# A change to a kernel

A Trainium2 kernel in raw Bass. Each change is traced through the code before it is run; then its result is given, and at the end why.

## The inputs

From the reference program:

~~~python
D_MODEL = 1024
BATCH = 1
SEQ = 256
DEPTH = 1
N_META = 16
ATTN_HEADS = 4
ATTN_HEAD_DIM = 64
ATTN_VALUE_DIM = 2 * ATTN_HEAD_DIM
ATTN_WIDTH = ATTN_HEADS * ATTN_VALUE_DIM
CONV_WIDTH = D_MODEL - ATTN_WIDTH
CONV_K = 3
MIX_WIDTH = ATTN_WIDTH + CONV_WIDTH
IN_PROJ_WIDTH = 3 * ATTN_WIDTH + 3 * CONV_WIDTH
N_EXPERTS = 16
EC_CAPACITY_FACTOR = 2
D_FF_EXPERT = 2 * D_MODEL
ROPE_THETA = 10000.0
Q_BLOCK = 128
NORM_EPS = 1e-6
N_BRANCHES = 4
BRANCH_WIDTH = 512
D_FF = 4 * D_MODEL
DN_HEADS = 4
DN_HEAD_DIM = 128
DN_CONV = 4
DN_CHUNK = 64
MLA_HEADS = 4
MLA_Q_RANK = 256
MLA_KV_RANK = 128
MLA_NOPE = 128
MLA_ROPE = 64
MLA_V = 128
MLA_QK_DIM = MLA_NOPE + MLA_ROPE
SG_GROUPS = 4
SG_GROUP_DIM = 128
SG_CHUNK = 128
FOX_HEADS = 4
FOX_HEAD_DIM = 128
D_IN = sum(IN_SPLITS)
_drawn_inputs = setup_inputs
def setup_inputs(seed=0):
    out = dict(first_inputs(seed))
    for name, value in second_inputs(seed + 1).items():
        if name != "x":
            out[name + "_2"] = value
    return out
def setup_inputs(seed=0):
    import zlib
    import numpy as np
    out = dict(_drawn_inputs(seed))
    spreads = {}
    factors = {'lambda_q1': 8.0,
     'attn_subln_g': 3.729,
     'ffn_norm_g': 3.964,
     'mla_q_norm_g_2': 6.351,
     'mla_kv_norm_g_2': 3.432,
     'mla_qk_q_g_2': 6.075,
     'mla_qk_k_g_2': 6.016,
     'fox_q_norm_g_2': 4.181,
     'fox_k_norm_g_2': 4.613,
     'dn_out_norm_g_2': 3.466,
     'sg_v_norm_g_2': 4.938,
     'sg_b_s_2': 3.411}
    for name, (base, spread) in spreads.items():
        noise = np.random.default_rng([zlib.crc32(name.encode()), seed]).standard_normal(out[name].shape)
        drawn = base * np.exp(spread * noise) if base else spread * noise
        out[name] = __import__('jax').numpy.asarray(drawn.astype(out[name].dtype))
    for name, factor in factors.items():
        out[name] = (out[name] * factor).astype(out[name].dtype)
    return out
~~~

## The kernel

This version passes the check below. Parts that the changes do not touch are left out, as marked.

~~~python
from contextlib import ExitStack
from itertools import cycle
import numpy as np
import concourse.bass as bass
from concourse import mybir
F32 = mybir.dt.float32
F32R = mybir.dt.float32r
I32 = mybir.dt.int32
ALU = mybir.AluOpType
ACT = mybir.ActivationFunctionType
AX = mybir.AxisListType.X
P = 128
D = 1024
L = 272
NM = 16
NE = 16
CAP = 34
EPS = 1e-6
# ... lines 19 to 24 stand in the diff
W_N1, W_CONV, W_DT, W_ALOG, W_OUTG, W_QN, W_KVN, W_QG, W_KG = 0, 8, 56, 60, 64, 65, 67, 68, 260
W_SGB, W_FQ, W_FK, W_FB, W_QGC, W_KGC, W_SGG = 452, 456, 457, 458, 462, 463, 470
NW2 = 982
TWO_PI = 6.283185307179586
C1 = 6.28125
C2 = float(np.float32(0.0019350051879882812))
C3 = TWO_PI - C1 - C2
V_MIXG, V_CONV, V_SUB, V_LAM, V_WR = 0, 8, 20, 21, 277
# ... lines 33 to 48 left out
def constants():
    c = np.zeros((P, NCST), np.float32)
    c[:, C_ID:C_ID + 128] = np.eye(P)
    c[:, C_ONE:C_ONE + 128] = 1.0
    for m in range(P):
        if m % 64 < 32:
            c[m + 32, C_ROT + m] = -1.0
        else:
            c[m - 32, C_ROT + m] = 1.0
    inv = (np.float32(10000.0) ** (-np.arange(0, 64, 2, dtype=np.float32) / np.float32(64))).astype(np.float32)
# ... lines 59 to 65 stand in the diff
    j, i = np.arange(P)[:, None], np.arange(P)[None, :]
    k[:, K_TRIC:K_TRIC + 128] = (j <= i) & (j // 64 == i // 64)
    k[:, K_TRI:K_TRI + 128] = j <= i
    k[:, K_ONE:K_ONE + 128] = 1.0
    k[:, K_BLK:K_BLK + 128] = j // 64 == i // 64
    k[:64, K_SEL:K_SEL + 128] = 1.0
    k[64:, K_SEL + 128:K_SEL + 256] = 1.0
    for n in range(6):
        s = 1 << n
        k[:, K_LEV + 128 * n:K_LEV + 128 * n + 128] = (i // s % 2 == 1) & (j // s == i // s - 1)
    k[:, K_MB + 128:K_MB + 256] = np.where(i <= j, 0.0, -1e30)
    k[:, K_INV:K_INV + 32] = (np.float32(10000.0) ** (-np.arange(0, 64, 2, dtype=np.float32) / np.float32(64)))[None, :]
# ... lines 78 to 88 left out
    def mark(self, name, *event, by=1):
        self.count[name] = self.count.get(name, 0) + by
        if not self.final:
            assert event not in self.value, event
        self.value[event] = (name, self.count[name])
        return self.sem(name), by
    def at(self, *event):
        if not self.final:
            return None, 0
        name, n = self.value[event]
        return self.sem(name), n
    def now(self, name):
        return self.sem(name), self.count.get(name, 0)
# ... lines 102 to 104 left out
    def wait_ge(self, sem, value):
        if sem is not None and self.reached.get(sem.name, 0) < value:
            self.e.wait_ge(sem, value)
            self.reached[sem.name] = value
class Rehearsal:
    def then_inc(self, sem, by):
        return self
# ... lines 112 to 116 left out
    def wait_ge(self, sem, value):
        return self
# ... lines 119 to 124 left out
        before, self.held[bank] = self.held.get(bank), tile
        self.where[tile] = bank
        return before
    def of(self, *tile):
        return self.where.get(tile, 0)
def bc(ap, axis, n):
    a = ap.unsqueeze(axis)
    shape = list(a.shape)
    shape[axis] = n
    return a.broadcast_to(shape)
# ... lines 135 to 138 left out
        def sb(name, col, cols, dt=F32):
            return nc.alloc_sbuf_tensor_at("sb_" + name, [P, cols], dt, offset=base + 4 * col)[:, :]
        self.cst = cst = sb("cst", 0, NCST)
        self.vec = vec = sb("vec", 992, 416)
        self.gbc = sb("gbc", 1408, 1024)
        hx = 2432
        self.H = sb("H", hx, 3072).rearrange("p (t d) -> p t d", t=3)
# ... lines 146 to 151 left out
        self.ident = cst[:, C_ID:C_ID + 128]
# ... lines 153 to 157 left out
        self.wr = vec[:, V_WR:V_WR + 128].rearrange("p (k c) -> p k c", k=8)
# ... lines 159 to 165 left out
        self.ss, self.rs, self.mhalf = small(4), small(4), small(16)
# ... lines 167 to 171 left out
        self.rt, self.m8 = small(12), small(8)
# ... lines 173 to 185 left out
        at = [ring0]
# ... lines 187 to 194 left out
        at[0] = ring0 + 2048 * (WH_SLOT + 2)
# ... lines 196 to 207 left out
        at[0] = mix0
        self.qraw, self.t1, self.t2 = take("qraw", 2 * L, 2), take("t1", 2 * L, 2), take("t2", 2 * L, 2)
        at[0] = ar0
        self.XN = take("XN", 3072, 3)
# ... lines 212 to 222 left out
        at[0] = ar0
        self.XG = take("XG", 8 * 576, 8)
        self.S = sb("S", at[0], 2 * NE * CAP, F32R).rearrange("p (a b c) -> p a b c", a=2, b=NE)
        at[0] += 2 * NE * CAP
        self.GA, self.GT = take("GA", 256, 2), take("GT", 256, 2)
        at[0] = ar0 + 6272
# ... lines 229 to 232 left out
        self.lg, self.af, self.ps = take("lg", 48, 3), take("af", 48, 3), take("ps", 48, 3)
        assert at[0] <= nc_top
        hi = sb("XNhi", xn0, 2048, F32R).rearrange("p (t c) -> p t c", t=2)
        lo = [sb("XNlo0", xn0 + 2048, 1024, F32R), sb("XNlo1", hx + 2048, 1024, F32R)]
        self.XNp = [[hi[:, ti, :] for ti in range(2)], lo]
        at[0] = ring0
# ... lines 239 to 248 left out
        self.raw = [sb(f"raw{r}", raw0 + 1024 * r, 1024) for r in range(RAW)]
        at[0] = raw0 + 1024 * RAW
        KW = take("KW", NK2 + NW2)
        self.KW, self.KT, self.VW = KW, KW[:, 0:NK2], KW[:, NK2:NK2 + NW2]
        at[0] = ring0 + 2048 * WP_SLOT
# ... lines 254 to 312 left out
        at[0] = big0
# ... lines 314 to 320 left out
        at[0] = big0 + 16384 + 4 * 256
# ... lines 322 to 328 left out
        w, hi, lo = (v.rearrange("p (k c) -> p k c", k=8) for v in (self.ring[i], self.wh[j % 5], self.ring_lo[i]))
# ... lines 330 to 333 left out
        at = (0, 2048, 2048, 0)[i] + m * 256
# ... lines 335 to 349 left out
def pe_program(pe, m, sig, banks):
    e, at, mark = pe.e, sig.at, sig.mark
    PS, ident = m.PS, m.ident
    def room(bank, *tile):
        before = banks.put(bank, *tile)
# ... lines 355 to 358 left out
    for ti, (c0, n) in enumerate(TT):
        for half in range(2):
# ... lines 361 to 365 left out
            ins.then_inc(*mark("pe_turn", "in", "hnT1", ti, half))
# ... lines 367 to 370 left out
    def proj(tile, bank, j):
        b = room(bank, *tile)
        hi = m.first_piece(j)[1]
# ... lines 374 to 376 left out
        hi, lo = first(j)
        for k in range(8):
            e.matmul(PS[:, b, 0:L], lo[:, k, :], m.hnp[0][:, k, :], start=False, stop=False)
        for ti in range(3):
            for half in range(2):
                pe.wait_ge(*at("hn lo", ti, half))
# ... lines 383 to 390 left out
    for ti in range(3):
        for half in range(2):
            pe.wait_ge(*at("hn hi", ti, half))
# ... lines 394 to 397 left out
    for ti, (c0, n) in enumerate(TT):
# ... lines 399 to 413 left out
    def scores(u):
        ti, h = divmod(u, 4)
        c0, n = TT[ti]
        for i in range(2):
# ... lines 418 to 421 left out
            rows = slice(64 * i, 64 * i + 64)
            e.matmul(PS[0:n, b, 0:L], m.qT[rows, h, c0:c0 + n], m.kT[rows, h, :], start=True, stop=True).then_inc(*mark("pe_attn", "in", "s", u, i))
    def turn_probs(u):
        ti, h = divmod(u, 4)
# ... lines 426 to 431 left out
    def values(u):
        ti, h = divmod(u, 4)
# ... lines 434 to 438 left out
        for kt, (k0, kn) in enumerate(TT):
# ... lines 440 to 442 left out
    def turn_out(ti):
        c0, n = TT[ti]
        b = room(5 if ti < 2 else 4, "oT", ti)
        pe.wait_ge(*at("o normed", ti))
        for h in range(4):
            ins = e.transpose(PS[:, b, h * 128:h * 128 + n], m.O[0:n, ti, h * 128:h * 128 + 128], ident[0:n, 0:n])
# ... lines 449 to 462 left out
    def out_tile(ti, db, bank):
        c0, n = TT[ti]
        b = room(bank, "wo", ti, db)
        for m4 in range(4):
            pe.wait_ge(*at("out", "conv", 3 * m4 + 2))
        pe.wait_ge(*at("out", "oT", ti))
        for c in range(8):
            pe.wait_ge(*at("w", 12 + c // 2))
            w = m.ring[ring_slot(12 + c // 2)]
# ... lines 472 to 485 stand in the diff
    turn_out(2)
    c0, n = TT[2]
    b = room(5, "wo2")
    pe.wait_ge(*at("out", "oT", 2))
    for c in range(4):
        for g in range(4):
            ch, db = 4 * (g % 2) + c, g // 2
            w = m.ring[ring_slot(12 + ch // 2)]
            o = (ch % 2) * 1024 + db * 512
# ... lines 495 to 515 stand in the diff
        pe.wait_ge(*at("aff", ti))
        ins = e.transpose(PS[0:16, b, c0:c0 + n], m.af[0:n, ti, :], ident[0:n, 0:n])
    ins.then_inc(*mark("pe_out", "in", "affT"))
    b = room(7, "ranksT")
    pe.wait_ge(*at("ranks"))
    for ti, (c0, n) in enumerate(TT[:2]):
        ins = e.transpose(PS[0:n, b, ti * 16:ti * 16 + 16], m.aT[0:16, c0:c0 + n], ident[0:16, 0:16])
    ins.then_inc(*mark("pe_out", "in", "ranksT"))
    misc = cycle((5, 6, 7))
    def gather(c):
        for half in range(2):
            b = room((4, 6)[c % 2] + half, "xg", c, half)
            for ti in range(2):
                pe.wait_ge(*at("xn hi", ti))
                pe.wait_ge(*at("xn lo", ti))
                pe.wait_ge(*at("slots", half, ti))
                for q in range(2):
                    ins = e.matmul(PS[:, b, 0:272], m.XNp[q][ti][:, c * 128:c * 128 + 128], m.S[:, ti, 8 * half:8 * half + 8, :],
                                   start=(ti == 0 and q == 0), stop=(ti == 1 and q == 1))
            ins.then_inc(*mark("pe_moe", "in", "xg", c, half))
# ... lines 536 to 556 left out
        for ti in range(2):
# ... lines 558 to 560 left out
    def scatter(p):
# ... lines 562 to 564 left out
        for db in range(2):
            for ti in range(2):
                b = room(next(misc), "sc", p, ti, db)
                e.matmul(PS[:, b, :], m.GT[:, ti, :], m.Y[:, db * 512:db * 512 + 512], start=True, stop=True).then_inc(*mark("pe_moe", "in", "sc", p, ti, db))
# ... lines 569 to 626 left out
        hi, lo = (x.rearrange("p (k c) -> p k c", k=8) for x in piece(n))
# ... lines 628 to 676 left out
    for ti in range(2):
# ... lines 678 to 699 left out
    for ti in range(2):
# ... lines 701 to 705 left out
        for ti in range(2):
# ... lines 707 to 797 left out
    for ti in range(2):
        pe.wait_ge(*at("kg", ti))
    eight(lambda r: m.KG[:, r // 4, r % 4, :], lambda r: m.XT[:, r, :], "W", 0)
    for c in range(4):
        ti, r0 = c // 2, 64 * (c % 2)
        rows = slice(r0, r0 + 64)
# ... lines 804 to 834 left out
        for ti in range(2):
# ... lines 836 to 845 left out
        for ti in range(2):
# ... lines 847 to 865 left out
        fox, h, ti = UNITS[u]
# ... lines 867 to 882 left out
        ti = UNITS[u][2]
# ... lines 884 to 889 left out
        fox, h, ti = UNITS[u]
# ... lines 891 to 933 left out
        for db in range(2):
# ... lines 935 to 963 left out
def act_program(act, m, sig, banks, t):
    e, at, mark, now = act.e, sig.at, sig.mark, sig.now
    PS, H = m.PS, m.H
# ... lines 967 to 973 left out
    for ti, (c0, n) in enumerate(TT):
        act.wait_ge(*at("x", ti))
        act.wait_ge(*now("act_norm"))
        e.activation(m.junk[0:n, :], H[0:n, ti, :], ACT.Square, accum_out=m.ss[0:n, ti:ti + 1]).then_inc(*mark("act_norm", "ss1", ti))
    def first_hi(j):
        w, hi, lo = m.first_piece(j)
# ... lines 980 to 985 left out
    def rows_hi(ti):
        c0, n = TT[ti]
        for half in range(2):
            k4 = slice(4 * half, 4 * half + 4)
            act.wait_ge(*at("out", "hnT1", ti, half))
            e.copy(m.hnp[0][:, k4, c0:c0 + n], m.hnT[:, k4, c0:c0 + n]).then_inc(*mark("act_norm", "hn hi", ti, half))
# ... lines 992 to 997 left out
    for n in range(8):
# ... lines 999 to 1005 left out
        if n == 3:
# ... lines 1007 to 1011 left out
            e.activation(m.l3, m.l2, ACT.Exp).then_inc(*mark("act_norm", "lambda exps"))
    for ti, (c0, n) in enumerate(TT):
# ... lines 1014 to 1020 left out
    def turned_probs(u):
# ... lines 1022 to 1027 left out
        e.copy(m.AT[:, u % 2, 0:2, 0:n], src).then_inc(*mark("act_attn", "AT half", u))
# ... lines 1029 to 1059 left out
    def square(ti):
        n = TT[ti][1]
        act.wait_ge(*at("in", "conv", 11))
        act.wait_ge(*now("act_out"))
        e.activation(m.junk[0:n, :], H[0:n, ti, :], ACT.Square, accum_out=m.ss[0:n, ti:ti + 1]).then_inc(*mark("act_out", "ss2", ti))
    def normed_hi(ti):
        act.wait_ge(*at("xn2", ti))
        act.wait_ge(*at("in", "o", 2))
        e.copy(m.XNp[0][ti], m.XN[:, ti, :]).then_inc(*mark("act_out", "xn hi", ti))
    def normed_turned(ti):
        c0, n = TT[ti]
        b = banks.of("hnT2", ti, 0)
        act.wait_ge(*at("in", "hnT2", ti, 0))
        src = PS[:, b, :].rearrange("p (k c) -> p k c", k=4)[:, :, 0:n]
        e.copy(m.hnT[:, 0:4, c0:c0 + n], src).then_inc(*mark("act_out", "out", "hnT2", ti, 0))
    act.wait_ge(*at("out", "wo", 0, 0))
    act.wait_ge(*at("out", "wo", 0, 1))
    act.wait_ge(*at("cos"))
    square(0)
    normed_hi(0)
    b = banks.of("wo2")
    act.wait_ge(*at("in", "wo2"))
    act.wait_ge(*at("in", "oT", 2))
    for g in range(1, 4):
        e.copy(m.O[0:NM, g - 1, :], PS[32 * g:32 * g + NM, b, :]).then_inc(*mark("act_out", "wo2 quarter", g))
# ... lines 1085 to 1101 stand in the diff
    e.dma_start(m.gbc, t["gbc"][1]).then_inc(*mark("ld_gbc", "gbc", 1, by=16))
    def hi(n):
        if n < P_END:
            act.wait_ge(*at("raw", raw_turn(n)))
            if n >= WR:
                act.wait_ge(*at(*piece_done(n - WR)))
            e.copy(m.wp_hi[n % WR], m.raw[raw_turn(n) % RAW]).then_inc(*mark("act_split", "hi", n))
    for c in range(8):
# ... lines 1110 to 1140 left out
    for ti in range(2):
        for db in range(2):
            act.wait_ge(*at("out", "sc", 7, ti, db))
        row_sums(H[:, ti, :], m.fr[:, ti:ti + 1], "h", ti)
    e.dma_start(m.SW, t["sgw"]).then_inc(*mark("ld_sgw", "sgw", by=16))
    for ti in range(2):
# ... lines 1147 to 1172 left out
        for ti in range(2):
# ... lines 1174 to 1191 left out
    e.activation(m.spa, m.spa, ACT.Exp, scale=-1.0).then_inc(*mark("act_gdn", "sp exp"))
    act.wait_ge(*at("out", "nat", 0, 1))
    e.activation(m.beta, m.MS[:, :, 452:456], ACT.Exp, scale=-1.0).then_inc(*mark("act_gdn", "beta exp"))
    act.wait_ge(*at("kw2"))
    e.activation(m.ea, m.VW[:, W_ALOG:W_ALOG + 4], ACT.Exp).then_inc(*mark("act_gdn", "ea"))
    act.wait_ge(*at("sp one"))
    e.activation(m.spa, m.spa, ACT.Ln).then_inc(*mark("act_gdn", "sp ln"))
    for ti in range(2):
        act.wait_ge(*at("in", "N", ti, 0))
        e.copy(m.N[:, ti, 0:4, :], PS[:, banks.of("N", ti, 0), :].rearrange("p (g c) -> p g c", g=4)).then_inc(*mark("act_gdn", "out", "N", ti, 0))
    for ti in range(2):
# ... lines 1203 to 1208 left out
    e.activation(m.eg, m.GC[:, 0:8], ACT.Exp).then_inc(*mark("act_gdn", "eg"))
    act.wait_ge(*at("ed"))
    e.activation(m.ed, m.ed, ACT.Exp).then_inc(*mark("act_gdn", "ed exp"))
# ... lines 1212 to 1218 left out
    for ti in range(2):
# ... lines 1220 to 1227 left out
    for ti in range(2):
# ... lines 1229 to 1232 left out
    for ti in range(2):
# ... lines 1234 to 1241 left out
    for ti in range(2):
# ... lines 1243 to 1318 left out
    for c in range(4):
        rows = slice(64 * (c % 2), 64 * (c % 2) + 64)
# ... lines 1321 to 1328 left out
        for ti in range(2):
# ... lines 1330 to 1336 left out
        for ti in range(2):
# ... lines 1338 to 1351 left out
        e.activation(S_, S_, ACT.Exp, bias=m.sr[:, o:o + 1], scale=1.0, accum_out=m.sr[:, o + 1:o + 2]).then_inc(*mark("act_attn2", "score exp", u))
# ... lines 1353 to 1359 left out
        fox, h, ti = UNITS[u]
# ... lines 1361 to 1421 left out
    for k in range(8):
        act.wait_ge(*at("in", "h2", k // 2))
        act.wait_ge(*at("in", "h2o", 1, 1))
        e.mul(m.hT[0][:, k, :], PS[:, banks.of("h2", k // 2), 256 * (k % 2):256 * (k % 2) + 256],
              m.vec[:, V_N2 + k:V_N2 + k + 1]).then_inc(*mark("act_norm2", "h2 hi", k))
# ... lines 1427 to 1443 left out
    for db in range(2):
        for ti in range(2):
            act.wait_ge(*at("out", "ff2", ti, db))
            e.dma_start(t["out"][:, ti, db * 512:db * 512 + 512], H[:, ti, db * 512:db * 512 + 512]).then_inc(*mark("st_out", "stored", ti, db, by=16))
# ... lines 1448 to 1466 left out
def dve_program(dve, m, sig, banks, t):
    e, at, mark, now = dve.e, sig.at, sig.mark, sig.now
    PS, H = m.PS, m.H
    mhalf, kk, rr, ang = m.mhalf, m.kk, m.rr, m.ang
    e.memset(mhalf, -0.5).then_inc(*mark("dve_norm", "mhalf"))
    for ti, (c0, n) in enumerate(TT):
        rs = m.rs[0:n, ti:ti + 1]
        dve.wait_ge(*at("ss1", ti))
        e.tensor_scalar(rs, m.ss[0:n, ti:ti + 1], 1.0 / D, EPS, ALU.mult, ALU.add).then_inc(*mark("dve_norm", "ms1", ti))
        dve.wait_ge(*at("rs1", ti))
        e.tensor_scalar(m.XN[0:n, ti, :], H[0:n, ti, :], rs, None, ALU.mult).then_inc(*mark("dve_norm", "xn1", ti))
    dve.wait_ge(*at("vec"))
    for ti, (c0, n) in enumerate(TT):
        for half in range(2):
            dve.wait_ge(*at("in", "hnT1", ti, half))
            src = PS[:, banks.of("hnT1", ti, half), :].rearrange("p (k c) -> p k c", k=4)[:, :, 0:n]
            g = bc(m.vec[:, V_MIXG + half * 4:V_MIXG + half * 4 + 4], 2, n)
            e.tensor_tensor(m.hnT[:, half * 4:half * 4 + 4, c0:c0 + n], src, g, ALU.mult).then_inc(*mark("dve_norm", "out", "hnT1", ti, half))
    def first_lo(j):
        w, hi, lo = m.first_piece(j)
        dve.wait_ge(*at("first hi", j))
        e.tensor_tensor(lo, w, hi.bitcast(F32), ALU.subtract).then_inc(*mark("dve_first", "first lo", j))
    first_lo(0)
    for ti, (c0, n) in enumerate(TT):
        for half in range(2):
            hn, hi, lo = (v[:, half * 4:half * 4 + 4, c0:c0 + n] for v in (m.hnT, *m.hnp))
            dve.wait_ge(*at("hn hi", ti, half))
            e.tensor_tensor(lo, hn, hi.bitcast(F32), ALU.subtract).then_inc(*mark("dve_norm", "hn lo", ti, half))
# ... lines 1495 to 1498 left out
    e.tensor_copy(m.posf, m.posi).then_inc(*mark("dve_norm", "posf"))
    dve.wait_ge(*now("dve_norm"))
    e.tensor_tensor(ang.rearrange("p (t c) -> p t c", t=2), bc(m.posf, 2, 32), bc(m.invf, 1, 2), ALU.mult).then_inc(*mark("dve_norm", "ang"))
    dve.wait_ge(*now("dve_norm"))
    e.tensor_scalar(kk, ang, 1.0 / TWO_PI, 12582912.0, ALU.mult, ALU.add).then_inc(*mark("dve_norm", "turns raw"))
    dve.wait_ge(*now("dve_norm"))
    e.tensor_scalar(kk, kk, -12582912.0, None, ALU.add).then_inc(*mark("dve_norm", "turns"))
    for i, (c, src) in enumerate(((C1, ang), (C2, rr), (C3, rr))):
        dve.wait_ge(*now("dve_norm"))
        e.scalar_tensor_tensor(rr, kk, -c, src, ALU.mult, ALU.add).then_inc(*mark("dve_norm", "less turns", i))
    dve.wait_ge(*now("dve_norm"))
    e.tensor_scalar(rr, rr, 3.1415925, -3.1415925, ALU.min, ALU.max).then_inc(*mark("dve_norm", "angle"))
    dve.wait_ge(*now("dve_norm"))
    e.tensor_scalar(kk, rr, TWO_PI / 4, TWO_PI / 2, ALU.add, ALU.is_gt).then_inc(*mark("dve_norm", "over"))
    dve.wait_ge(*now("dve_norm"))
    e.scalar_tensor_tensor(kk, kk, -TWO_PI, rr, ALU.mult, ALU.add).then_inc(*mark("dve_norm", "wrapped"))
    dve.wait_ge(*now("dve_norm"))
# ... lines 1516 to 1521 stand in the diff
    e.tensor_tensor(lt, vl[:, :, 0, :], vl[:, :, 1, :], ALU.mult).then_inc(*mark("dve_norm", "lambda products"))
    dve.wait_ge(*now("dve_norm"))
    e.tensor_reduce(m.l2, lt, AX, ALU.add).then_inc(*mark("dve_norm", "lambda sums"))
    def rotated(n):
        which, h = divmod(n, 4)
        j = n % 2
        dve.wait_ge(*at("in", "rot", n))
        dve.wait_ge(*at("rotm"))
# ... lines 1530 to 1543 left out
    e.tensor_tensor(m.lam[:, 0:1], m.l3[:, 1:2], m.l3[:, 0:1], ALU.subtract).then_inc(*mark("dve_rope", "lambda raw"))
# ... lines 1545 to 1553 left out
    def softmax(u):
        ti, h = divmod(u, 4)
        n = TT[ti][1]
        j = u % 2
        rowm, rowl, rows, rowr = (m.st[0:n, 8 * j + 2 * q:8 * j + 2 * q + 2] for q in range(4))
        for i in range(2):
            dve.wait_ge(*at("in", "s", u, i))
            e.tensor_reduce(rowm[:, i:i + 1], PS[0:n, banks.of("s", u, i), 0:L], AX, ALU.max, negate=True).then_inc(*mark("dve_attn", "rowmax", u, i))
# ... lines 1562 to 1565 left out
        e.reciprocal(rowr, rows).then_inc(*mark("dve_attn", "row inverse", u))
# ... lines 1567 to 1571 left out
        e.tensor_scalar(m.Am[0:n, j, :], m.Pm[0:n, j, 1, :], rowl[:, 1:2], None, ALU.mult).then_inc(*mark("dve_attn", "A half", u))
# ... lines 1573 to 1599 left out
    def out_sums(ti):
        n = TT[ti][1]
        ss, sr = m.oss[0:n, 4 * ti:4 * ti + 4], m.osr[0:n, 4 * ti:4 * ti + 4]
        dve.wait_ge(*at("o squares", ti))
        e.tensor_reduce(ss, m.Osq[0:n, :].rearrange("p (h d) -> p h d", h=4), AX, ALU.add).then_inc(*mark("dve_attn", "o sums", ti))
        dve.wait_ge(*now("dve_attn"))
        e.tensor_scalar(sr, ss, 1.0 / 128, EPS, ALU.mult, ALU.add).then_inc(*mark("dve_attn", "o means", ti))
    def out_normed(ti):
        n = TT[ti][1]
# ... lines 1609 to 1611 left out
        e.tensor_tensor(o3, o3, bc(sr, 2, 128), ALU.mult).then_inc(*mark("dve_attn", "o normed", ti))
    def out_turned(ti):
        c0, n = TT[ti]
        dve.wait_ge(*at("in", "oT", ti))
        e.tensor_scalar(m.mixT[:, 0:4, c0:c0 + n], PS[:, banks.of("oT", ti), :].rearrange("p (h c) -> p h c", h=4)[:, :, 0:n],
                        m.vec[:, V_SUB:V_SUB + 1], 0.8, ALU.mult, ALU.mult).then_inc(*mark("dve_attn", "out", "oT", ti))
    for u in range(12):
        softmax(u)
        conv(u)
        if u == 0:
            values_sum()
        if u in (5, 9):
            out_sums(u // 4 - 1)
        if u in (6, 10):
            out_normed(u // 4 - 1)
        if u in (7, 11):
# ... lines 1628 to 1638 stand in the diff
    def normed_lo(ti):
        dve.wait_ge(*at("xn hi", ti))
        e.tensor_tensor(m.XNp[1][ti], m.XN[:, ti, :], m.XNp[0][ti].bitcast(F32), ALU.subtract).then_inc(*mark("dve_out", "xn lo", ti))
    def normed_turned(ti):
        c0, n = TT[ti]
# ... lines 1644 to 1656 stand in the diff
    dve.wait_ge(*at("in", "wo2"))
    h0, h1 = H[0:NM, 2, 0:512], H[0:NM, 2, 512:1024]
    dve.wait_ge(*at("wo2 quarter", 3))
    e.tensor_tensor(h0, h0, PS[0:NM, b, :], ALU.add).then_inc(*mark("dve_out", "out", "wo2"))
    e.tensor_tensor(h1, h1, m.O[0:NM, 1, :], ALU.add).then_inc(*mark("dve_out", "meta part"))
    dve.wait_ge(*now("dve_out"))
# ... lines 1663 to 1679 stand in the diff
        e.tensor_scalar(m.af[0:n, ti, :], m.lg[0:n, ti, :], rinv, None, ALU.mult).then_inc(*mark("dve_out", "aff", ti))
    aT, wk = m.aT, m.wk
    dve.wait_ge(*at("in", "affT"))
    e.tensor_copy(aT[0:16, 0:L], PS[0:16, banks.of("affT"), 0:L]).then_inc(*mark("dve_route", "out", "affT"))
    e.memset(aT[0:16, L:L + 6], 2.0).then_inc(*mark("dve_route", "pad"))
    cur = aT
    for r in range(5):
        nxt = wk[:, r % 2, :]
        dve.wait_ge(*now("dve_route"))
        e.max(m.m8[0:16, :], cur[0:16, :]).then_inc(*mark("dve_route", "max8", r))
        dve.wait_ge(*now("dve_route"))
        e.match_replace(nxt[0:16, :], m.m8[0:16, :], cur[0:16, :], -1.0).then_inc(*mark("dve_route", "taken", r))
        cur = nxt
    mk, cs, fin = wk[0:16, 1, 0:L], aT[0:16, 0:L], wk[0:16, 0, 0:L]
    dve.wait_ge(*now("dve_route"))
    e.tensor_scalar(mk, fin, -1.0, None, ALU.is_equal).then_inc(*mark("dve_route", "mask"))
# ... lines 1696 to 1704 stand in the diff
    dve.wait_ge(*now("dve_route"))
    for half in range(2):
        e0, e1 = 8 * half, 8 * half + 8
        for ti in range(2):
            e.tensor_tensor(m.S[:, ti, e0:e1, :], bc(m.iota[:, 0:CAP], 1, 8), bc(m.ps[:, ti, e0:e1], 2, CAP), ALU.is_equal).then_inc(*mark("dve_route", "slots", half, ti))
    e.memset(m.XG[:, :, NE * CAP:576], 0.0).then_inc(*mark("dve_route", "xg pad"))
    e.memset(m.GA, 0.0).then_inc(*mark("dve_route", "ga zero"))
    def lo(n):
        if n < P_END:
            dve.wait_ge(*at("hi", n))
            e.tensor_tensor(m.wp_lo[n % WR], m.raw[raw_turn(n) % RAW], m.wp_hi[n % WR].bitcast(F32), ALU.subtract).then_inc(*mark("dve_split", "lo", n))
    def scattered(p):
        for db in range(2):
            for ti in range(2):
                hv = H[:, ti, db * 512:db * 512 + 512]
                dve.wait_ge(*at("in", "sc", p, ti, db))
                e.tensor_tensor(hv, hv, PS[:, banks.of("sc", p, ti, db), :], ALU.add).then_inc(*mark("dve_moe", "out", "sc", p, ti, db))
# ... lines 1722 to 1724 left out
    dve.wait_ge(*now("dve_route"))
    for ex in range(NE):
# ... lines 1727 to 1731 left out
        if ex % 2 == 0:
            if ex >= 2:
                scattered(p - 1)
            for ti in range(2):
                if p > 0:
                    dve.wait_ge(*at("in", "gt", p - 1))
                e.tensor_tensor(m.GA[:, ti, :].rearrange("p (e s) -> p e s", e=2)[:, :, 0:CAP], m.S[:, ti, 2 * p:2 * p + 2, :].bitcast(F32),
                                bc(m.af[:, ti, 2 * p:2 * p + 2], 2, CAP), ALU.mult).then_inc(*mark("dve_moe", "gated", p, ti))
# ... lines 1740 to 1751 left out
    for k in range(8):
        src, g = turned(k)
        dve.wait_ge(*at("early hi", k - k % 2 + 1))
        e.scalar_tensor_tensor(m.hTu[1][:, k, :], src, g, m.hTu[0][:, k, :].bitcast(F32), ALU.mult, ALU.subtract).then_inc(*mark("dve_norm2", "early lo", k))
    dve.wait_ge(*now("dve_moe"))
    dve.wait_ge(*at("gbc", 1))
    for ti in range(2):
        e.tensor_tensor(m.XB[:, ti, :], H[:, ti, :], m.gbc, ALU.mult).then_inc(*mark("dve_norm2", "hg", ti))
    for ti in range(2):
        x = m.fr[:, ti:ti + 1]
        dve.wait_ge(*at("sums", "h", ti))
        e.tensor_scalar(x, x, 1.0 / D, EPS, ALU.mult, ALU.add).then_inc(*mark("dve_norm2", "mean h", ti))
    lo(3)
    for ti in range(2):
# ... lines 1766 to 1768 left out
        e.scalar_tensor_tensor(z, y, 1.0 / D, x, ALU.mult, ALU.mult).then_inc(*mark("dve_norm2", "mean hg", ti))
        dve.wait_ge(*now("dve_norm2"))
        e.tensor_scalar(z, z, x, EPS, ALU.mult, ALU.add).then_inc(*mark("dve_norm2", "mean hg eps", ti))
    for ti in range(2):
        x, z = m.fr[:, ti:ti + 1], m.fr[:, 4 + ti:5 + ti]
        dve.wait_ge(*at("power hg", ti))
        e.tensor_scalar(z, z, x, None, ALU.mult).then_inc(*mark("dve_norm2", "h1 scale", ti))
        dve.wait_ge(*now("dve_norm2"))
        e.tensor_scalar(m.ZD[:, 128 * ti:128 * ti + 128], m.ident, z, None, ALU.mult).then_inc(*mark("dve_norm2", "diagonal", ti))
# ... lines 1778 to 1786 left out
    for j in range(4):
        s_ = slice(2 * j, 2 * j + 2)
        dve.wait_ge(*at("h1 hi", j))
        e.tensor_tensor(m.hT[1][:, s_, :], m.tmp[:, s_, :], m.hT[0][:, s_, :].bitcast(F32), ALU.subtract).then_inc(*mark("dve_norm2", "h1 lo", j))
# ... lines 1791 to 1808 left out
    for n in range(18, P_NAT + 9 + 3):
        lo(n)
        if n < 20:
            ti = n - 18
            e.scalar_tensor_tensor(H[:, ti, :], H[:, ti, :], m.fr[:, ti:ti + 1], m.gbc, ALU.mult, ALU.mult).then_inc(*mark("dve_norm2", "residual", ti))
    def nat(s):
        lo(P_NAT + s + 3)
    def mean_of(c, mean, *event):
        dve.wait_ge(*at("sums", *event))
        e.tensor_scalar(c, c, mean, EPS, ALU.mult, ALU.add).then_inc(*mark("dve_side", "mean", *event))
    spx, spa, beta = m.spx, m.spa, m.beta
    for ti in range(2):
        dve.wait_ge(*at("out", "nat", 0, ti))
    e.tensor_tensor(spx[:, :, 0:4], m.MS[:, :, 448:452], bc(m.VW[:, W_DT:W_DT + 4], 1, 2), ALU.add).then_inc(*mark("dve_gdn", "sp dt"))
# ... lines 1823 to 1845 left out
    for ti in range(2):
# ... lines 1847 to 1864 left out
    for ti in range(2):
# ... lines 1866 to 1882 left out
    for ti in range(2):
# ... lines 1884 to 1889 left out
        for ti in range(2):
# ... lines 1891 to 1896 left out
        for name, a, z, mean in parts[:2]:
# ... lines 1898 to 2011 left out
    for c in range(4):
        ti, r0 = c // 2, 64 * (c % 2)
        rows = slice(r0, r0 + 64)
# ... lines 2015 to 2044 left out
        for ti in range(2):
# ... lines 2046 to 2070 left out
    def softmax(u):
        fox, h, ti = UNITS[u]
        nk = 128 * ti + 128
        S_, o = m.SCs[u % 4][:, 0:nk], 3 * (u % 4)
        bias, scale = (m.DM[:, h % 2, ti, 0:nk], 128.0 ** -0.5) if fox else (m.MB[:, 256 - nk:256], m.c4["q", ti][:, h:h + 1])
# ... lines 2076 to 2125 left out
    def branch_lo(i):
# ... lines 2127 to 2129 left out
        e.tensor_tensor(m.BH[:, 1, i % 2, :], m.BTf[:, 1024 * BPOS[i]:1024 * BPOS[i] + 1024], m.BH[:, 0, i % 2, :].bitcast(F32),
                        ALU.subtract).then_inc(*mark("dve_merge", "branch lo", i))
# ... lines 2132 to 2151 left out
    for c in range(8):
        dve.wait_ge(*at("MT hi", c))
        e.scalar_tensor_tensor(m.hT[1][:, c, :], m.MT[:, c, :], 0.5, m.hT[0][:, c, :].bitcast(F32), ALU.mult, ALU.subtract).then_inc(*mark("dve_merge", "MT lo", c))
    for c in range(8):
        lo(P_OUT + c + 3)
    for db in range(2):
        for ti in range(2):
            hv = H[:, ti, db * 512:db * 512 + 512]
            dve.wait_ge(*at("in", "h2o", ti, db))
            dve.wait_ge(*at("residual", ti))
            e.tensor_tensor(hv, hv, PS[:, banks.of("h2o", ti, db), :], ALU.add).then_inc(*mark("dve_merge", "out", "h2o", ti, db))
    for k in range(8):
# ... lines 2164 to 2166 left out
        e.scalar_tensor_tensor(m.hT[1][:, k, :], PS[:, banks.of("h2", j), 256 * (k % 2):256 * (k % 2) + 256], m.vec[:, V_N2 + k:V_N2 + k + 1],
                               m.hT[0][:, k, :].bitcast(F32), ALU.mult, ALU.subtract).then_inc(*mark("dve_norm2", *event))
    def hidden_lo(i):
        s_ = m.RL[:, i % 8, 1, :]
        dve.wait_ge(*at("ff hi", i))
        e.tensor_tensor(m.fh[1][:, i, :], s_, m.fh[0][:, i, :].bitcast(F32), ALU.subtract).then_inc(*mark("dve_ff", "ff lo", i))
    for i in range(32):
# ... lines 2174 to 2181 left out
        if i in (8, 10):
            r = m.fr[:, 4 + i // 2:5 + i // 2]
            dve.wait_ge(*at("sums", "h2", i // 2 - 4))
            e.tensor_scalar(r, r, 1.0 / D, EPS, ALU.mult, ALU.add).then_inc(*mark("dve_norm2", "mean h2", i // 2 - 4))
            dve.wait_ge(*now("dve_norm2"))
            e.reciprocal(r, r).then_inc(*mark("dve_norm2", "h2 scale", i // 2 - 4))
# ... lines 2188 to 2190 left out
    for db in range(2):
        for ti in range(2):
            hv = H[:, ti, db * 512:db * 512 + 512]
            dve.wait_ge(*at("in", "ff2", ti, db))
            dve.wait_ge(*at("h2 scale", ti))
            e.scalar_tensor_tensor(hv, PS[:, banks.of("ff2", ti, db), :], m.fr[:, 8 + ti:9 + ti], hv, ALU.mult, ALU.add).then_inc(*mark("dve_ff", "out", "ff2", ti, db))
def pool_program(pool, m, sig, banks, t):
    e, at, mark, now = pool.e, sig.at, sig.mark, sig.now
    mhalf, KT, VW = m.mhalf, m.KT, m.VW
    pool.wait_ge(*at("mhalf"))
    for ti, (c0, n) in enumerate(TT):
        rs = m.rs[0:n, ti:ti + 1]
        pool.wait_ge(*at("ms1", ti))
        pool.wait_ge(*now("pool_first"))
        e.tensor_tensor(rs, rs, mhalf[0:n, 0:1], ALU.pow).then_inc(*mark("pool_first", "rs1", ti))
    for n in range(8):
# ... lines 2207 to 2210 left out
        pool.wait_ge(*now("pool_first"))
        e.tensor_tensor(m.t1[:, n % 2, :], m.qraw[:, n % 2, :], m.cosT, ALU.mult).then_inc(*mark("pool_first", "q cos", n))
    e.memset(m.up[:, :, 0:1], 0.0).then_inc(*mark("pool_first", "up left"))
    e.memset(m.up[:, :, L + 1:L + 2], 0.0).then_inc(*mark("pool_first", "up zero"))
    for ti, (c0, n) in enumerate(TT):
# ... lines 2216 to 2218 left out
        pool.wait_ge(*now("pool_first"))
        e.tensor_tensor(m.Osq[0:n, :], m.O[0:n, ti, :], m.O[0:n, ti, :], ALU.mult).then_inc(*mark("pool_first", "o squares", ti))
        sr = m.osr[0:n, 4 * ti:4 * ti + 4]
        pool.wait_ge(*at("o means", ti))
        pool.wait_ge(*now("pool_first"))
        e.tensor_tensor(sr, sr, mhalf[0:n, 0:4], ALU.pow).then_inc(*mark("pool_first", "o power", ti))
    for ti in (0, 2, 1):
        c0, n = TT[ti]
        rs = m.rs[0:n, ti:ti + 1]
# ... lines 2228 to 2233 stand in the diff
        e.tensor_tensor(m.wp_lo[n], m.raw[n], m.wp_hi[n].bitcast(F32), ALU.subtract).then_inc(*mark("pool_norm", "lo", n))
    pool.wait_ge(*at("in", "sc", 7, 1, 1))
    e.memset(m.cb[:, :, 0:3], 0.0).then_inc(*mark("pool_norm", "cb zero"))
    for name, o in (("h", 0), ("hg", 4)):
        for ti in range(2):
            x = m.fr[:, o + ti:o + ti + 1]
            pool.wait_ge(*at("mean " + name if o == 0 else "mean hg eps", ti))
            pool.wait_ge(*now("pool_norm"))
            e.tensor_tensor(x, x, mhalf[:, 0:1], ALU.pow).then_inc(*mark("pool_norm", "power " + name, ti))
    pool.wait_ge(*now("pool_norm"))
    def power(c, G, *event):
        pool.wait_ge(*at("mean", *event))
# ... lines 2246 to 2249 left out
    for name, table, o in (("q", m.rope_q, W_QG + 128), ("k", m.rope_k, W_KG + 128)):
        g1, g2 = (bc(VW[:, o + 32 * i:o + 32 * i + 32], 1, 2) for i in range(2))
        for i, (a, g) in enumerate(((m.cosN, g1), (m.sinN, g2), (m.cosN, g2), (m.sinN, g1))):
            e.tensor_tensor(table[:, i], a, g, ALU.mult).then_inc(*mark("pool_side", "table", name, i))
    for ti in range(2):
        power(m.n8[ti], 8, "n8", ti)
    def turned(out, x, table, w, *event):
# ... lines 2257 to 2261 left out
        e.tensor_tensor(out[..., 0:32], w[0], w[1], ALU.subtract).then_inc(*mark("pool_side", "turned first", *event))
        e.tensor_tensor(out[..., 32:64], w[2], w[3], ALU.add).then_inc(*mark("pool_side", *event))
    for ti in range(2):
        pool.wait_ge(*at("out", "nat", 0, ti))
        turned(m.KR[:, ti, :], m.MS[:, ti, 384:448], [m.rope_k[:, i, ti, :] for i in range(4)], [m.kr_w[:, i, :] for i in range(4)], "k rotated", ti)
    def level_mask(n):
        pool.wait_ge(*now("pool_side"))
        mask = KT[:, K_LEV + 128 * n:K_LEV + 128 * n + 128]
        e.tensor_tensor(m.M[n % 2], m.LT, bc(mask, 1, 8), ALU.mult).then_inc(*mark("pool_side", "level", n))
    for ti in range(2):
# ... lines 2272 to 2296 left out
    for ti in range(2):
# ... lines 2298 to 2303 left out
    for ti in range(2):
# ... lines 2305 to 2314 left out
def sp_program(sp, m, sig, banks, t):
    e, at, mark = sp.e, sig.at, sig.mark
# ... lines 2317 to 2345 left out
    def fetch(i, src):
# ... lines 2347 to 2350 left out
        elif i == 1:
            sp.wait_ge(*at("ident"))
            sp.wait_ge(*at("vec"))
# ... lines 2354 to 2377 left out
    def fetch_raw(r, src, freed):
# ... lines 2379 to 2382 left out
        e.dma_start(m.raw[r % RAW][:, 0:src.shape[1]], src).then_inc(*mark(f"raw{r % RAW}", "raw", r, by=16))
# ... lines 2384 to 2399 left out
        m.PS = ctx.enter_context(nc.psum_tensor("PS", [P, 8, 512], F32))
        sig = Signals(lambda name: ctx.enter_context(nc.semaphore(name)))
        banks = Banks()
# ... lines 2403 to 2425 left out
def pack_T(w):
    K, N = w.shape
    return np.ascontiguousarray(w.reshape(K // 128, 128, N // 256, 256).transpose(2, 1, 0, 3)).reshape(N // 256, 128, -1)
def pack_N(w):
    K, N = w.shape
    a = w.reshape(K // 512, 4, 128, N // 512, 512).transpose(3, 0, 2, 1, 4)
    return np.ascontiguousarray(a).reshape(-1, 128, 2048)
def tiles(w):
    return np.ascontiguousarray(w.reshape(8, 128, -1, 128).transpose(2, 1, 0, 3)).reshape(-1, 128, 1024)
def blocks(w):
    return np.ascontiguousarray(w.reshape(4, 2, 128, -1, 512).transpose(3, 0, 2, 1, 4)).reshape(-1, 128, 1024)
def pack_R(w):
    K, N = w.shape
    return np.ascontiguousarray(w.reshape(K // 256, 2, 128, N).transpose(0, 2, 1, 3)).reshape(-1, 128, 2 * N)
def col(v):
    return np.ascontiguousarray(v.reshape(-1, 128).T)
def layout(i):
    a = {}
    a["x"] = np.ascontiguousarray(i["x"][0].reshape(2, 128, D).transpose(1, 0, 2))
    a["meta"] = np.ascontiguousarray(i["meta_tokens"])
# ... lines 2446 to 2451 stand in the diff
    a["w_in"] = np.concatenate([pack_T(order[0]), pack_T(order[1]), pack_N(w[:, 1024:1536]), pack_T(np.concatenate(tri, 1))])
    a["w_out"] = pack_R(i["w_out"][0])
    g = np.stack([i[n][0].reshape(NE, 4, 2, 128, 2048) for n in ("w_gate", "w_up")], 3)
    a["w_gate_up"] = np.ascontiguousarray(g.transpose(0, 1, 4, 2, 3, 5)).reshape(NE, 4, 128, 8192)
    a["w_down"] = np.ascontiguousarray(i["w_down"][0].reshape(NE, 2, 8, 128, D).transpose(0, 1, 3, 2, 4)).reshape(NE, 2, 128, 8 * D)
    v = np.zeros((P, NVEC), np.float32)
    v[:, V_MIXG:V_MIXG + 8] = col(i["mix_norm_g"][0])
    cw = i["conv_w"][0]
# ... lines 2460 to 2466 left out
    v[:, V_N2:V_N2 + 8] = col(i["norm2_g_2"][0])
    a["vec"] = v
    g = np.zeros((2, P, D), np.float32)
    g[0] = i["ffn_norm_g"][0][None, :]
    g[1] = i["final_norm_g"][None, :]
    a["gbc"] = g
    a["pos"] = np.ascontiguousarray(i["positions_2"][0].reshape(2, 128).T)
    w = i["w_in_2"][0]
    q_, z_, a_, b_, cq, ckv, kr, su, sv, fq, ff, gt = np.split(
        w, np.cumsum([1536, 512, 4, 4, 256, 128, 64, 512, 512, 1536, 4])[:11], axis=1)
    misc = np.concatenate([cq, ckv, kr, a_, b_, ff, np.zeros((D, 52), np.float32)], 1)
    rows = lambda w: w.reshape(-1, 128, 1024)
    a["w2"] = np.concatenate([
        tiles(q_), blocks(np.concatenate([misc, z_, su, sv, fq], 1)), tiles(gt),
        *(x.reshape(4, 128, 4, 2, 128).transpose(2, 1, 3, 0, 4).reshape(4, 128, 1024) for x in i["w_branch_2"][0]),
        rows(i["w_out_2"][0]), tiles(i["w_ff1_2"][0]), rows(i["w_ff2_2"][0])])
    a["w2_uq"] = np.ascontiguousarray(i["mla_w_uq_2"][0].reshape(2, 128, 768))
    a["w2_ukv"] = np.ascontiguousarray(i["mla_w_ukv_2"][0])
    a["sgw"] = np.ascontiguousarray(i["sg_w_s_2"][0].transpose(2, 0, 1))
# ... lines 2486 to 2516 left out
~~~

## The check

Each version is built for the chip and then run in the instruction-level simulator with its race detector on. The run must end, and the outputs must be finite and agree with the reference within bounds. A version can fail by a data race, a semaphore race, a deadlock, NaN or inf, wrong values, a read of memory that it has not written, or a refusal by the build. The simulator fills memory that was never written with NaN and refuses most reads of bytes that still belong to an earlier tile. The race detector takes semaphore waits and drains, with what follows from them, as order. Queue order serves between TensorE's matmuls and transposes, except in the row-tile case below; on another engine it does not order a compute instruction's write after an earlier compute instruction's read, whatever the distance. It also counts as data races, when nothing orders them, two engines on one PSUM bank and 32-partition quadrant, reads included; two matmuls from different row tiles of one tiling mode into one bank and quadrant; and two Pool instructions in which different Q7 cores both read or both write the same 16 partitions, the cores being counted from each operand's start partition. A wait on an engine's compute instruction covers its earlier compute instructions. Most reads of SBUF or PSUM bytes last written under another tensor's name are refused, padding included.

## Change 1, to the kernel above

~~~diff
--- before.py
+++ after.py
@@ -19,6 +19,7 @@
 TT = [(16, 128), (144, 128), (0, 16)]
 C_ID, C_ONE, C_ROT, C_COS, C_SIN, C_IOTA = 0, 128, 256, 384, 656, 928
 C_GF, C_N1 = 964, 972
+C_FG = 980
 NCST = 992
 K_TRIC, K_TRI, K_ONE, K_BLK, K_SEL, K_LEV, K_MB, K_INV = 0, 128, 256, 384, 512, 768, 1536, 1792
 NK2 = 1824
@@ -59,7 +60,7 @@
     ang = np.arange(L, dtype=np.float32)[:, None] * inv[None, :]
     c[:, C_COS:C_COS + L] = np.tile(np.cos(ang).T, (4, 1))
     c[:, C_SIN:C_SIN + L] = np.tile(np.sin(ang).T, (4, 1))
-    c[:, C_IOTA:C_IOTA + 64] = np.arange(64)[None, :]
+    c[:, C_IOTA:C_IOTA + 36] = np.arange(1, 37)[None, :]
     return c
 def constants_2():
     k = np.zeros((P, NK2), np.float32)
@@ -472,14 +473,14 @@
             o = (c % 2) * 1024 + db * 512
             ins = e.matmul(PS[0:n, b, :], m.mixT[:, c, c0:c0 + n], w[:, o:o + 512], start=(c == 0), stop=(c == 7))
         ins.then_inc(*mark("pe_out", "in", "wo", ti, db))
-    def turn_normed(ti, b0, b1):
+    def turn_rows(ti, b0, b1):
         c0, n = TT[ti]
         for half in range(2):
             b = room((b0, b1)[half], "hnT2", ti, half)
-            pe.wait_ge(*at("xn2", ti))
+            pe.wait_ge(*(at("out", "wo", ti, half) if ti < 2 else at("meta rows")))
             for k in range(4):
                 c = half * 4 + k
-                ins = e.transpose(PS[:, b, k * 128:k * 128 + n], m.XN[0:n, ti, c * 128:c * 128 + 128], ident[0:n, 0:n])
+                ins = e.transpose(PS[:, b, k * 128:k * 128 + n], m.H[0:n, ti, c * 128:c * 128 + 128], ident[0:n, 0:n])
             ins.then_inc(*mark("pe_out", "in", "hnT2", ti, half))
     out_tile(0, 0, 0)
     out_tile(0, 1, 1)
@@ -495,21 +496,21 @@
             ins = e.matmul(PS[32 * g:32 * g + n, b, :], m.mixT[:, ch, c0:c0 + n], w[:, o:o + 512], start=(c == 0), stop=(c == 3),
                            tile_position=(0, 32 * g))
     ins.then_inc(*mark("pe_out", "in", "wo2"))
-    turn_normed(0, 6, 7)
+    turn_rows(0, 6, 7)
     out_tile(1, 0, 2)
+    turn_rows(2, 0, 1)
     out_tile(1, 1, 3)
-    turn_normed(2, 0, 1)
+    turn_rows(1, 2, 3)
     def logits(ti, bank):
         c0, n = TT[ti]
         b = room(bank, "lg", ti)
-        pe.wait_ge(*at("out", "hnT2", ti, 0))
-        pe.wait_ge(*at("out", "hnT2", ti, 1))
+        pe.wait_ge(*at("router gains"))
         for k in range(8):
+            pe.wait_ge(*at("out", "hnT2", ti, k // 4))
             ins = e.matmul(PS[0:n, b, 0:16], m.hnT[:, k, c0:c0 + n], m.wr[:, k, :], start=(k == 0), stop=(k == 7))
         ins.then_inc(*mark("pe_out", "in", "lg", ti))
     logits(0, 4)
     logits(2, 5)
-    turn_normed(1, 2, 3)
     logits(1, 6)
     b = room(7, "affT")
     for ti, (c0, n) in enumerate(TT):
@@ -1085,17 +1086,18 @@
     normed_turned(0)
     act.wait_ge(*at("meta rows"))
     square(2)
+    normed_turned(2)
     act.wait_ge(*at("out", "wo", 1, 0))
     act.wait_ge(*at("out", "wo", 1, 1))
     square(1)
-    normed_turned(2)
-    normed_hi(1)
     normed_turned(1)
     for ti in (0, 2, 1):
         c0, n = TT[ti]
         b = banks.of("lg", ti)
+        if ti == 1:
+            normed_hi(1)
         act.wait_ge(*at("logit max", ti))
-        e.activation(m.lg[0:n, ti, :], PS[0:n, b, 0:16], ACT.Exp, bias=m.rt[0:n, 4 * ti:4 * ti + 1], scale=1.0,
+        e.activation(m.lg[0:n, ti, :], PS[0:n, b, 0:16], ACT.Exp, bias=m.rt[0:n, 4 * ti:4 * ti + 1], scale=m.rs[0:n, ti:ti + 1],
                      accum_out=m.rt[0:n, 4 * ti + 1:4 * ti + 2]).then_inc(*mark("act_out", "out", "lg", ti))
     act.wait_ge(*at("ranks"))
     act.wait_ge(*at("in", "ranksT"))
@@ -1516,6 +1518,8 @@
     e.tensor_scalar(kk, kk, TWO_PI / 4, 3.1415925, ALU.add, ALU.min).then_inc(*mark("dve_norm", "quarter on"))
     dve.wait_ge(*now("dve_norm"))
     e.tensor_scalar(kk, kk, -3.1415925, None, ALU.max).then_inc(*mark("dve_norm", "angle cos"))
+    dve.wait_ge(*at("vec"))
+    e.tensor_tensor(m.wr, m.wr, bc(m.cst[:, C_FG:C_FG + 8], 2, 16), ALU.mult).then_inc(*mark("dve_norm", "router gains"))
     e.tensor_tensor(m.g1, m.cst[:, C_GF:C_GF + 8], m.cst[:, C_N1:C_N1 + 8], ALU.mult).then_inc(*mark("dve_norm", "gains"))
     vl = m.vec[:, V_LAM:V_LAM + 256].rearrange("p (i a d) -> p i a d", i=2, a=2)
     lt = m.lt.rearrange("p (i d) -> p i d", i=2)
@@ -1628,11 +1632,13 @@
             out_turned(u // 4 - 1)
     out_sums(2)
     out_normed(2)
+    def mean(ti):
+        n = TT[ti][1]
+        dve.wait_ge(*at("ss2", ti))
+        e.tensor_scalar(m.rs[0:n, ti:ti + 1], m.ss[0:n, ti:ti + 1], 1.0 / D, EPS, ALU.mult, ALU.add).then_inc(*mark("dve_out", "ms2", ti))
     def normed(ti):
         n = TT[ti][1]
         rs = m.rs[0:n, ti:ti + 1]
-        dve.wait_ge(*at("ss2", ti))
-        e.tensor_scalar(rs, m.ss[0:n, ti:ti + 1], 1.0 / D, EPS, ALU.mult, ALU.add).then_inc(*mark("dve_out", "ms2", ti))
         dve.wait_ge(*at("rs2", ti))
         dve.wait_ge(*at("gbc", 0))
         e.scalar_tensor_tensor(m.XN[0:n, ti, :], H[0:n, ti, :], rs, m.gbc[0:n, :], ALU.mult, ALU.mult).then_inc(*mark("dve_out", "xn2", ti))
@@ -1644,13 +1650,14 @@
         dve.wait_ge(*at("in", "hnT2", ti, 1))
         src = PS[:, banks.of("hnT2", ti, 1), :].rearrange("p (k c) -> p k c", k=4)[:, :, 0:n]
         e.tensor_copy(m.hnT[:, 4:8, c0:c0 + n], src).then_inc(*mark("dve_out", "out", "hnT2", ti, 1))
-    def residual(ti):
-        for db in range(2):
-            hv = H[:, ti, db * 512:db * 512 + 512]
-            dve.wait_ge(*at("in", "wo", ti, db))
-            e.tensor_tensor(hv, hv, PS[:, banks.of("wo", ti, db), :], ALU.add).then_inc(*mark("dve_out", "out", "wo", ti, db))
-    residual(0)
+    def residual(ti, db):
+        hv = H[:, ti, db * 512:db * 512 + 512]
+        dve.wait_ge(*at("in", "wo", ti, db))
+        e.tensor_tensor(hv, hv, PS[:, banks.of("wo", ti, db), :], ALU.add).then_inc(*mark("dve_out", "out", "wo", ti, db))
+    residual(0, 0)
+    residual(0, 1)
     out_turned(2)
+    mean(0)
     normed(0)
     normed_lo(0)
     b = banks.of("wo2")
@@ -1663,17 +1670,24 @@
     e.tensor_tensor(h0, h0, m.O[0:NM, 0, :], ALU.add).then_inc(*mark("dve_out", "meta half"))
     e.tensor_tensor(h1, h1, m.O[0:NM, 2, :], ALU.add).then_inc(*mark("dve_out", "meta rows"))
     normed_turned(0)
-    normed(2)
-    residual(1)
+    mean(2)
+    residual(1, 0)
+    normed_turned(2)
+    residual(1, 1)
+    mean(1)
+    normed_turned(1)
     normed(1)
-    normed_turned(2)
-    normed_turned(1)
-    normed_lo(1)
     for ti in (0, 2, 1):
-        c0, n = TT[ti]
-        rmax, rsum, rinv = (m.rt[0:n, 4 * ti + q:4 * ti + q + 1] for q in range(3))
+        n = TT[ti][1]
+        rmax = m.rt[0:n, 4 * ti:4 * ti + 1]
         dve.wait_ge(*at("in", "lg", ti))
-        e.tensor_reduce(rmax, PS[0:n, banks.of("lg", ti), 0:16], AX, ALU.max, negate=True).then_inc(*mark("dve_out", "logit max", ti))
+        e.tensor_reduce(rmax, PS[0:n, banks.of("lg", ti), 0:16], AX, ALU.max, negate=True).then_inc(*mark("dve_out", "logit max raw", ti))
+        dve.wait_ge(*at("rs2", ti))
+        dve.wait_ge(*now("dve_out"))
+        e.tensor_scalar(rmax, rmax, m.rs[0:n, ti:ti + 1], None, ALU.mult).then_inc(*mark("dve_out", "logit max", ti))
+    for ti in (0, 2, 1):
+        n = TT[ti][1]
+        rsum, rinv = (m.rt[0:n, 4 * ti + q:4 * ti + q + 1] for q in (1, 2))
         dve.wait_ge(*at("out", "lg", ti))
         e.reciprocal(rinv, rsum).then_inc(*mark("dve_out", "aff inverse", ti))
         dve.wait_ge(*now("dve_out"))
@@ -1696,9 +1710,7 @@
     dve.wait_ge(*now("dve_route"))
     e.tensor_tensor_scan(cs, m.ones[0:16, 0:1].broadcast_to([16, L]), mk, 0.0, ALU.mult, ALU.add).then_inc(*mark("dve_route", "count"))
     dve.wait_ge(*now("dve_route"))
-    e.tensor_tensor(cs, cs, mk, ALU.mult).then_inc(*mark("dve_route", "masked"))
-    dve.wait_ge(*now("dve_route"))
-    e.tensor_scalar(cs, cs, -1.0, None, ALU.add).then_inc(*mark("dve_route", "ranks"))
+    e.tensor_tensor(cs, cs, mk, ALU.mult).then_inc(*mark("dve_route", "ranks"))
     b = banks.of("ranksT")
     dve.wait_ge(*at("in", "ranksT"))
     e.tensor_copy(m.ps[:, 0:2, :], PS[:, b, 0:32].rearrange("p (t c) -> p t c", t=2)).then_inc(*mark("dve_route", "out", "ranksT"))
@@ -2228,6 +2240,8 @@
         pool.wait_ge(*at("ms2", ti))
         pool.wait_ge(*now("pool_first"))
         e.tensor_tensor(rs, rs, mhalf[0:n, 0:1], ALU.pow).then_inc(*mark("pool_first", "rs2", ti))
+    pool.wait_ge(*at("xn hi", 1))
+    e.tensor_tensor(m.XNp[1][1], m.XN[:, 1, :], m.XNp[0][1].bitcast(F32), ALU.subtract).then_inc(*mark("pool_first", "xn lo", 1))
     pool.wait_ge(*now("pool_first"))
     for n in range(3):
         pool.wait_ge(*at("hi", n))
@@ -2446,6 +2460,7 @@
     a["cst"] = constants()
     a["cst"][:, C_GF:C_GF + 8] = col(i["final_norm_g"])
     a["cst"][:, C_N1:C_N1 + 8] = col(i["norm1_g_2"][0])
+    a["cst"][:, C_FG:C_FG + 8] = col(i["ffn_norm_g"][0])
     w = i["w_in"][0]
     order = [w[:, 512:1024], w[:, 0:512]]
     tri = [w[:, o + 128 * m:o + 128 * m + 128] for m in range(4) for o in (1536, 2560, 2048)]
~~~

### Trace

1. The hunks in the diff's order.
 - C_FG = 980 is added beside C_GF and C_N1, with NCST 992 unchanged.
 - The iota table shrinks to 36 columns holding 1..36.
 - `turn_rows` transposes H instead of XN, with new waits.
 - PE order becomes out_tile(1,0), turn_rows(2), out_tile(1,1), turn_rows(1); `logits` waits "router gains".
 - ScalarE moves `normed_turned(2)` earlier and `normed_hi(1)` later; its Exp gets scale rs.
 - VectorE multiplies wr by the ffn gain, splits `mean` from `normed`, splits `residual`, drops `normed(2)` and `normed_lo(1)`, and scales the logit maximum.
 - The rank loses its -1.
 - Pool gains "xn lo" 1, reading XN and XNhi and writing XNlo1.
 - layout fills C_FG.

2. Constant columns. C_IOTA 928 plus 36 ends at 964 = C_GF; C_GF ends at 972, C_N1 at 980, C_FG at 988, under 992. The slot test reads `m.iota[:, 0:CAP]`, values 1..34. Five rounds of eight take 40 entries, six of them the 2.0 pads, so 34 are chosen. The count runs 1..34 at chosen columns and times the mask is 0 elsewhere, which matches no iota value. The one-based rank and the one-based table agree.

3. Router arithmetic. Previously logits were (H·rs·g)·wr. Now wr becomes g·wr, the PSUM value is H·(g·wr), and Exp uses scale rs with bias rmax. `negate=True` gives -max, then times rs gives -rs·max, which is right because rs is positive. wr is [P,8,16] and `bc(..., 2, 16)` is [P,8,16]. The Trainium skill's ScalarE page allows scale and bias as per-partition operands. The in-place rmax multiply stands behind `now("dve_out")`, and its rs operand behind "rs2". These values close.

4. Could the reordered waits lock up? VectorE: residual(0,·), out_turned(2), mean(0), normed(0), normed_lo(0), the meta sums, normed_turned(0), mean(2), residual(1,0), normed_turned(2), residual(1,1), mean(1), normed_turned(1), normed(1).
 - mean(2) needs "ss2" 2, which ScalarE issues before its normed_turned(2).
 - normed_turned(2) needs PE's turn_rows(2), issued after out_tile(1,0), needing "meta rows", already issued.
 - residual(1,1) needs out_tile(1,1), which follows turn_rows(2).
 - turn_rows(1) needs "out wo" 1, marked by both residuals; square(1) needs the same.
 - Pool takes 0, 2, 1, the order of mean.
 - ScalarE issues lg 0, lg 2, then normed_hi(1), which needs only "xn2" 1, then lg 1. VectorE forms all three maxima before it waits for any "out lg".
 Every wait points at an instruction already reachable, so no cycle appears.

5. Banks. turn_rows(2, 0, 1) replaces wo 0 in banks 0 and 1, whose readers are the residual(0,·) adds. turn_rows(1, 2, 3) replaces wo 1 in banks 2 and 3 after those residual adds, on which it waits explicitly. In every tile half 0 is evacuated by ScalarE and half 1 by VectorE, from separate banks. No new pair shares a bank.

6. XNlo1 is placed at `hx + 2048`, which is H's third tile. Pool now writes it. Can it overwrite meta rows that PE still transposes? Pool waits "xn hi" 1; ScalarE issues that after "xn2" 1; VectorE's normed(1) comes after its own normed_turned(2), which waits "in hnT2" 2 half 1. ScalarE's square(2) is earlier on ScalarE. So all meta reads precede the write. This overlay is ordered.

7. The other side of the moved subtraction is its reads. Pool's `e.tensor_tensor(m.XNp[1][1], m.XN[:, 1, :], ...)` reads XN columns 1024..2047 from ar0. XN is taken at `at[0] = ar0` as 3072 columns in 3 tiles. XG is also taken at `at[0] = ar0`, 8 × 576 = 4608 columns. Which writes to XG come early?

8. VectorE issues `e.memset(m.XG[:, :, NE * CAP:576], 0.0)` after the slots. NE·CAP is 544, so row k is written at columns 576k+544..576k+575: k=0 544..575, k=1 1120..1151, k=2 1696..1727, k=7 4576..4607. Rows 1 and 2 lie inside XN tile 1, columns 1024..2047, on all 128 partitions. Hence the memset writes bytes that Pool's new instruction reads.

9. Does anything make VectorE wait for Pool's "xn lo" 1 before that memset? The earlier `normed_lo(1)` ran on VectorE itself, where a later `now("dve_route")` followed its completion; the diff deletes it, and with it the wait on "xn hi" 1. Following VectorE's waits after normed(1):
 - "in lg" 0, 2, 1: PE, whose logits wait "router gains" and "out hnT2", not Pool.
 - "rs2" ti: Pool's pow for tile 1, which stands before "xn lo" 1 and so does not cover it.
 - "out lg": ScalarE; lg 1 follows normed_hi(1), so the ScalarE copy's read of XN is covered, but ScalarE waits there for no Pool subtraction.
 - "in affT" and "in ranksT": PE, before any gather; these wait "aff" and "ranks", not Pool.
 - `now("dve_route")`: VectorE's own counter.
 The printed lines from the scan through the slots to the memset are complete, and none waits on pool_first after "rs2".

10. Does a different route order the two? PE's gather does wait "xn lo", but it also waits "slots" and comes after ranksT; its wait orders the gather's later evacuations, not the VectorE memset, which depends on no gather. From the other direction Pool waits only for "xn hi" 1 and never for VectorE's memset. The overview page of the Trainium skill says that engines have separate streams synchronized only through semaphores, so neither order is established. In time the subtraction probably ends earlier, since max8 rounds lie between, but between two engines the detector takes only waits and drains as order.

11. The remaining places: the slots write S at ar0+4608, beyond XN; GA and GT lie beyond that too. `normed_lo(0)` stays on VectorE, with later self-waits before the memset. The "router gains" product sits beside "gains", which reads the same cst tile. Nothing else stands out.

12. Weighing: values and ordering of the router path hold, and no deadlock or refusal shows. The unordered pair in steps 8 to 10, Pool's read of XN tile 1 against VectorE's pad memset of XG, is present on every schedule, so a data race is the expected first failure. What could undo it is only an unseen placement detail inside `take`.

Verdict before the run: it fails with a data race (chance of passing: 7 in 100).

### Result

The version failed with a data race.

~~~text
RaceCondition: Single-core race (core 0)
WRITE(sb_XG_99) without proper synchronization with prior op READ(sb_XN_76) which is Pool instruction #28, but this WRITE is only synchronized with Pool instructions through #27.
Prior Instruction I-4502 :  PL TensorTensor wait:S[act_out]>=13 out=[dt.float32r@sb_XNlo1_111_set:[[1024, 128], [1, 1024]]] in=[dt.float32@sb_XN_76_set+1024:[[3072, 128], [1, 1024]], dt.float32@sb_XNhi_109_set+1024:[[2048, 128], [1, 1024]]] op=AluOpType.subtract  update:S[pool_first]++1
Current Instruction I-2916 : DVE Memset out=[dt.float32@sb_XG_99_set+544:[[4608, 128], [576, 8], [1, 32]]] mode=Const constant=0  update:S[dve_route]++1
~~~

## Trying a fix

Steps 7 to 10 found it: the DVE Memset on `sb_XG` from column 544 covers columns of `sb_XN` that Pool instruction #28, "xn lo" 1, reads from 1024 on. VectorE's waits reach only Pool #27, the "rs2" 1 power. The memset needs a wait for "xn lo" 1.

~~~diff
--- before.py
+++ after.py
@@ -1720,4 +1720,5 @@
         for ti in range(2):
             e.tensor_tensor(m.S[:, ti, e0:e1, :], bc(m.iota[:, 0:CAP], 1, 8), bc(m.ps[:, ti, e0:e1], 2, CAP), ALU.is_equal).then_inc(*mark("dve_route", "slots", half, ti))
+    dve.wait_ge(*at("xn lo", 1))
     e.memset(m.XG[:, :, NE * CAP:576], 0.0).then_inc(*mark("dve_route", "xg pad"))
     e.memset(m.GA, 0.0).then_inc(*mark("dve_route", "ga zero"))
~~~

The wait puts Pool's subtraction, and so its read of XN tile 1, before the memset. Pool needs only "xn hi" 1 there, which ScalarE issues after "xn2" 1, so no cycle forms. XG's evacuations already follow a gather that waits for "xn lo" 1. No count or space changes. The remaining risk is a second race that this one hid, perhaps over XNlo1 or at lines left out; the printed orders around the router look complete. Chance of passing: 86 in 100.

The patched version passed the check.

The run confirms the missing wait; it was not run on a chip. The patch cures the fault: VectorE writes the pad only after Pool's read. It gives up the overlap of the pad memset, and of VectorE's work behind it, with that subtraction. The wait could also stand before the slots. That "XG's evacuations already follow a gather" rests partly on left-out evacuation lines; the gather's own waits are printed.

## Why change 1 failed

The rule is the checker's: between two engines, only waits and drains, with what follows from them, count as order. Before the change `normed_lo(1)` stood on VectorE, and a later `now("dve_out")` wait on its own counter put it before the memset.

The Trainium skill's overview page says that engines run in parallel, synchronized only by semaphores. On a chip the subtraction could thus read zeros in place of XN, and the low piece would hold minus the high piece in those columns. Nothing ensures that Pool finishes first; this was not run on a chip.

The trace in hindsight. Steps 8 and 9 decided it and hold: the column overlap, and the finding that the wait on "rs2" does not cover the subtraction. Step 4 is wrong to say that `normed_hi(1)` needs only "xn2" 1: it also names "in o" 2. `normed_hi(0)` has already met that wait, so the finding of no cycle stands. Step 7 rested on `take`, whose body is left out; the race report settles the doubt that step 12 kept open. The pass of the patched version fits steps 2 to 6, on the values, the waits, the banks and the overlay of XNlo1 on H; it settles nothing about the chip.

To carry over. When an instruction moves to another engine, look for every conflicting access to the bytes of its operands, under their own names or under those of buffers laid over them. Check that each is still ordered with it. For a later access, a wait on the moved instruction, on a later compute instruction of its engine, or a chain of waits through another engine will do; a wait on the instruction before it will not.
